# A change to a kernel

A Trainium2 kernel in Tile. Each change is traced through the code before it is run; then its result is given, and at the end why.

## The inputs

From the reference program:

~~~python
D_MODEL = 1024
BATCH = 1
SEQ = 512
DEPTH = 2
GRID_W = 64
CTX_LEN = 256
HEAD_DIM = 64
BRANCH_W = 256
N_BRANCH = 4
A_Q_HEADS = 4
A_KV_HEADS = 2
D_Q_HEADS = 4
D_KV_HEADS = 2
FNET_GROUPS = 4
SGU_GROUPS = 4
GROUP_W = 64
CHUNK = 128
Q_BLOCK = 128
WINDOW = 128
ROPE_BASE = 10000.0
EPS = 1e-6
KV_W = 128
IN_SIZES = (BRANCH_W, KV_W, KV_W, BRANCH_W,
            BRANCH_W, KV_W, KV_W, BRANCH_W,
            BRANCH_W, BRANCH_W,
            BRANCH_W, BRANCH_W, BRANCH_W)
IN_W = 9 * BRANCH_W + 4 * KV_W
CHUNK_2 = 64
ROPE_THETA = 10000.0
NORM_EPS = 1e-6
F32 = jnp.float32
SSM_HEAD_DIM = 64
SSM_HEADS = D_MODEL // SSM_HEAD_DIM
SSM_INNER = SSM_HEADS * SSM_HEAD_DIM
SSM_STATE = 128
SSM_GROUPS = 2
CONV_WIDTH = 4
SSM_CONV_CH = SSM_INNER + 2 * SSM_GROUPS * SSM_STATE
DIFF_HEAD_DIM = 64
DIFF_HEADS = D_MODEL // (2 * DIFF_HEAD_DIM)
DIFF_WIDTH = DIFF_HEADS * 2 * DIFF_HEAD_DIM
EVEN_SIZES = (SSM_INNER, SSM_CONV_CH, SSM_HEADS, DIFF_WIDTH, DIFF_WIDTH, DIFF_WIDTH)
def setup_inputs(seed=0):
    out = dict(first_inputs(seed))
    for name, value in second_inputs(seed + 1).items():
        if name != "x":
            out[name + "_2"] = value
    return out
def setup_inputs(seed=0):
    import zlib
    import numpy as np
    out = dict(_drawn_inputs(seed))
    spreads = {}
    factors = {'ctx': 3.239,
     'norm_w': 6.703,
     'qn_a': 8.0,
     'kn_a': 8.0,
     'qn_d': 8.0,
     'kn_d': 8.0,
     'sink_d': 8.0,
     'b_sp': 8.0,
     'b_merge': 8.0,
     'norm_mix_2': 20.873,
     'ev_conv_b_2': 58.688,
     'ev_d_skip_2': 200.0,
     'ev_gate_norm_2': 64.0,
     'ev_subln_2': 64.0,
     'od_lam_re_2': 64.0,
     'od_lam_im_2': 37.272,
     'od_log_step_2': 42.32,
     'od_b_re_2': 54.544,
     'od_b_im_2': 54.12,
     'od_c_re_2': 53.008,
     'od_c_im_2': 54.224,
     'od_d_skip_2': 64.0,
     'od_b_glu_2': 200.0,
     'od_q_norm_2': 200.0,
     'od_kv_norm_2': 200.0,
     'norm_ffn_2': 34.674,
     'norm_final_2': 186.497,
     'ev_lambdas_2': 3.704}
    for name, (base, spread) in spreads.items():
        noise = np.random.default_rng([zlib.crc32(name.encode()), seed]).standard_normal(out[name].shape)
        drawn = base * np.exp(spread * noise) if base else spread * noise
        out[name] = jnp.asarray(drawn.astype(out[name].dtype))
    for name, factor in factors.items():
        out[name] = (out[name] * factor).astype(out[name].dtype)
    return out
~~~

## The kernel

This version passes the check below. Parts that the changes do not touch are left out, as marked.

~~~python
import itertools
import math
from contextlib import ExitStack, nullcontext
import numpy as np
import concourse.bass as bass
import concourse.tile as tile
from concourse import mybir
F32 = mybir.dt.float32
F32R = mybir.dt.float32r
BF16 = mybir.dt.bfloat16
I32 = mybir.dt.int32
AF = mybir.ActivationFunctionType
ALU = mybir.AluOpType
AX = mybir.AxisListType
PSUM = bass.MemoryType.PSUM
P = 128
# ... lines 17 to 82 left out
class Kern:
    def __init__(self, ctx, tc, I, out, dbg=None):
        self.tc, self.I, self.out, self.dbg = tc, I, out, dbg or {}
        nc = self.nc = tc.nc
        self.V, self.S, self.G, self.T = nc.vector, nc.scalar, nc.gpsimd, nc.tensor
        self.uid = 0
        self.nb, self.hbm, self.ad = {}, {}, {}
# ... lines 90 to 94 left out
        self.wp = pool("wp", 2)
        self.sm = pool("sm", 3)
        self.mm = pool("mm", 2, space=PSUM)
        self.tp = pool("tp", 2, space=PSUM)
        self.banks, self.turn = [(self.mm, "mm")] * 2, 0
        self.urgent = False
    def tl(self, pool, shape, dt=F32, tag="t", bufs=None):
        self.uid += 1
        kw = {} if bufs is None else {"bufs": bufs}
        return pool.tile(list(shape), dt, name=f"{tag}_{self.uid}", tag=tag, **kw)
    def mt(self):
        self.turn += 1
        pool, tag = self.banks[self.turn % len(self.banks)]
        return self.tl(pool, [P, 512], F32, tag)
# ... lines 109 to 113 left out
    def pool(self, st, name, bufs=1, **k):
# ... lines 115 to 122 left out
    def setup(self):
        nc, I = self.nc, self.I
# ... lines 125 to 140 left out
        self.l0p = self.pool(self.st0, "l0", side="right")
# ... lines 142 to 146 left out
        self.toks = [self.load_tok(self.l0p, 0)]
        self.vec_cols(0)
    def setup1(self):
        nc, I = self.nc, self.I
# ... lines 151 to 157 left out
    def setup_cols(self):
# ... lines 159 to 162 left out
        self.G.tensor_copy(mb[:, 0, :], self.ident)
        self.G.tensor_copy(mb[:, 1:3, :], self.mk)
# ... lines 165 to 180 left out
        ps = self.tl(self.tp, [P, 512], F32, "tp")
# ... lines 182 to 186 left out
    def wload(self, src, kt, n, pool=None, tag="w"):
        if pool is None:
            raw, hi, lo = (self.tl(self.wp, [P, kt, n], t, "w" + m) for t, m in ((F32, "raw"), (F32R, "hi"), (F32R, "lo")))
        else:
            raw = self.tl(pool, [P, kt, n], F32, tag + "raw", bufs=1)
            hi, lo = (self.tl(pool, [P, kt, n], F32R, tag + m, bufs=2) for m in ("hi", "lo"))
        if not isinstance(src, list):
            self.nc.sync.dma_start(raw, src)
        else:
            for i, s in enumerate(src):
                self.nc.sync.dma_start(raw[:, :, i * n // len(src):(i + 1) * n // len(src)], s)
        h = (kt + 1) // 2
        with self.tc.high_priority() if self.urgent else nullcontext():
            for a, b, e in ((0, h, self.V), (h, kt, self.G)):
                self.S.copy(hi[:, a:b], raw[:, a:b])
                e.tensor_tensor(lo[:, a:b], raw[:, a:b], hi[:, a:b].bitcast(F32), ALU.subtract)
        return hi, lo
    def mm3(self, ps, lh, ll, rh, rl, first, last):
        self.T.matmul(ps, lh, rh, start=first, stop=False)
        self.T.matmul(ps, lh, rl, start=False, stop=False)
        self.T.matmul(ps, ll, rh, start=False, stop=last)
    def fm(self, ps, w, c0, act, n, m=P, first=True, last=True):
        kt = len(act)
        for k in range(kt):
            self.mm3(ps, w[0][:, k, c0:c0 + m], w[1][:, k, c0:c0 + m], act[k][0][:, :n], act[k][1][:, :n],
                     first and k == 0, last and k == kt - 1)
    def tm(self, ps, w, c0, n, act, t0, m=P, first=True, last=True):
        kt = len(act)
        for k in range(kt):
            self.mm3(ps, act[k][0][:, t0:t0 + m], act[k][1][:, t0:t0 + m], w[0][:, k, c0:c0 + n],
                     w[1][:, k, c0:c0 + n], first and k == 0, last and k == kt - 1)
    def split(self, hi, lo, src, n=None, eng=None):
        self.S.copy(hi, src)
        (eng or self.V).tensor_tensor(lo, src, hi.bitcast(F32), ALU.subtract)
    def rsq(self, src, scale, eps, shape, tag="rsq"):
        V = self.V
# ... lines 223 to 225 left out
        V.tensor_scalar(x, src, scale, eps, ALU.mult, ALU.add)
# ... lines 227 to 229 left out
        for _ in range(3):
# ... lines 231 to 236 left out
        ps = self.tl(self.tp, [P, 512], F32, "tp")
# ... lines 238 to 240 left out
    def add_sq(self, pool, ssq, src, k, tag="sq", bufs=2):
        if k == 0:
            self.S.activation(ssq, src, AF.Square)
            return
        sq = self.tl(pool, [P, src.shape[-1]], F32, tag, bufs=bufs)
        self.S.activation(sq, src, AF.Square)
        (self.V if k == 7 else self.G).tensor_tensor(ssq, ssq, sq, ALU.add)
    def bcast(self, r, nt):
        ps = self.tl(self.tp, [P, 512], F32, "tp")
# ... lines 250 to 253 left out
    def norm_fm(self, tp, xs, n, ssq, w, bias, hi_tag, lo_tag, pool):
# ... lines 255 to 259 left out
        for k in range(8):
# ... lines 261 to 266 left out
            act.append((hi, lo))
            yield
        return act
    def norm_begin(self, w):
        self.nw, self.act = w, []
        self.ssq = self.tl(self.np, [P, 512], F32, "ssq")
    def norm_feed(self, x, pool, tag="sq", bufs=2):
        k = len(self.act)
        hi, lo = self.tl(self.hp, [P, 512], F32R, "hhi"), self.tl(self.hp, [P, 512], F32R, "hlo")
        self.S.activation(hi, x, AF.Copy, scale=self.nw[:, k:k + 1])
        self.V.scalar_tensor_tensor(lo, x, self.nw[:, k:k + 1], hi.bitcast(F32), ALU.mult, ALU.subtract)
        self.act.append((hi, lo))
        self.add_sq(pool, self.ssq, x, k, tag, bufs)
    def norm_units(self):
        pend = []
        n = 0
        while True:
            f = yield
            n += 1
            if f is not None:
                pend.append(f)
# ... lines 288 to 292 left out
            while pend and (f is None or len(pend) > 1):
                pend.pop(0)()
    def silu_c(self):
# ... lines 296 to 299 left out
        self.sT = self.tl(self.cp, [P, 8, 32], F32, "sT")
        self.V.memset(self.sT, 0.0)
        for i in range(2):
            self.V.tensor_scalar(self.sT[:, :, i], t[:, 8 * i:8 * i + 8], 0.5, None, ALU.mult)
    def ada_alloc(self, l):
        ad = self.ad[l] = self.tl(self.cp, [P, 2, 24], F32, f"ada{l}")
        self.nb[l] = {i: (ad[:, i, 8:16], ad[:, i, 0:8], ad[:, i, 16:24]) for i in range(2)}
        hb = self.hbm[l] = self.tl(self.cp, [P, 32], F32, f"hbm{l}")
        self.V.tensor_scalar(hb, self.col("b_merge", l), 0.5, None, ALU.mult)
    def ada(self, l, parts):
        w = self.I["w_ada"][l]
        bad = self.col("b_ada", l)
        ad = self.ad[l]
        ms = [m for m in range(12) if m // 8 in parts]
        def load(m):
            part, k = divmod(m, 8)
            if part == 0:
                src = w[k * P:(k + 1) * P, 0:2048].rearrange("p (a n) -> p a n", a=2)
            else:
                src = w[2 * k * P:2 * (k + 1) * P, 2048:3072].rearrange("(a p) n -> p a n", p=P)
            raw = self.tl(self.wp, [P, 2, 1024], F32, "wraw")
            self.nc.sync.dma_start(raw, src)
            return raw
        ahead = 1
        raws = [load(m) for m in ms[:ahead]]
        ps = None
        for x, m in enumerate(ms):
            if x + ahead < len(ms):
                raws.append(load(ms[x + ahead]))
            raw = raws.pop(0)
            part, k = divmod(m, 8)
            if k == 0:
                ps = self.mt()
            for a in range(2):
                for j in range(2):
                    g, row, n = (2 * a + j, k, 8) if part == 0 else (2 * a + j, 2 * k + a, 4)
                    self.T.matmul(ps[32 * g:32 * g + 32, :], self.sT[:, row, :], raw[:, a, j * 512:(j + 1) * 512],
                                  start=(k == 0), stop=(k == n - 1))
            if m in (7, 11):
                sb = self.tl(self.wp, [P, 512], F32, "wraw")
                self.V.tensor_copy(sb, ps)
                pt = self.tl(self.tp, [P, 512], F32, "tp")
                for b in range(4):
                    self.T.transpose(pt[:, b * P:b * P + P], sb[:, b * P:(b + 1) * P], self.ident)
                ptv = pt.rearrange("p (b r) -> p b r", b=4)
                for i in range(2):
                    for g in range(4):
                        o = 4 * g if part == 0 else 16 + g % 2 * 4
                        dst = ad[:, i, o:o + 4]
                        add = dst if part and g > 1 else bad[:, o:o + 4]
                        self.V.tensor_tensor(dst, ptv[:, :, 32 * g + i], add, ALU.add)
            if m == 7:
                nw = self.col("norm_w", l)
                for i in range(2):
                    self.V.scalar_tensor_tensor(ad[:, i, 8:16], ad[:, i, 8:16], 1.0, nw, ALU.add, ALU.mult)
            yield
    def load_tok(self, pool, which):
        src, nt = (self.I["x"][0], 4) if which == 0 else (self.I["ctx"][0], 2)
        t = self.tl(pool, [P, nt, 1024], F32, f"xtok{which}")
        for a in range(nt):
            self.nc.sync.dma_start(t[:, a], src[a * P:(a + 1) * P])
        return t, nt
    def layer0_norm(self, i, hcp):
        xt, nt = self.toks[i]
        ss = self.tl(self.sm, [P, nt], F32, "l0ss")
        sq = self.tl(self.hp, [P, 1024], BF16, "hhi")
        for t in range(nt):
            self.S.activation(sq, xt[:, t, :], AF.Square, accum_out=ss[:, t:t + 1])
        r = self.rsq(ss, 1.0 / 1024, EPS, [P, nt], "nrm")
        for t in range(nt):
            self.V.tensor_scalar(xt[:, t, :], xt[:, t, :], r[:, t:t + 1], None, ALU.mult)
        n = nt * P
        xn = [self.tl(*((self.xp, [P, 512], F32, "x"), (hcp, [P, 256], F32, "xc"))[i]) for _ in range(8)]
        yield xn, n
        for k in range(8):
            ps = self.tl(self.tp, [P, 512], F32, "tp")
# ... lines 376 to 412 stand in the diff
        pt = self.tl(self.tp, [P, 512], F32, "tp")
        for b in range(4):
            self.T.transpose(pt[:, b * P:b * P + P], sb[:, b * P:(b + 1) * P], self.ident)
# ... lines 416 to 479 stand in the diff
                (self.S.copy if br else self.V.tensor_copy)(kvt[br][:, tt, :], pss[tt][:, 256 * br:256 * br + 256])
        return acts, ap, [(t[:, :, 0:128], t[:, :, 128:256]) for t in kvt]
    def block1(self):
        for l in range(2):
            self.layer(l, self.bst, self.hcp)
    def win(self, l, c0, n=256):
        return self.wload(self.I["w_in"][l][:, c0:c0 + n].rearrange("(k p) n -> p k n", p=P), 8, n)
    def layer(self, l, bst, hcp):
        nc, V, S, G, T, I = self.nc, self.V, self.S, self.G, self.T, self.I
        full = l == 0
        ls = ExitStack()
        if not full:
            yp = self.pool(ls, "y1", 8)
        asx = ExitStack()
        ex = ExitStack()
        self.lend(ex)
# ... lines 496 to 502 stand in the diff
            self.setup_cols()
            self.setup2_load()
            self.vst.close()
            self.st0.close()
        else:
            nb = self.nb[1]
            acts, qp, kvs = self.proj_kv(l, asx, self.gc, self.norm_fm(
                self.l1p, self.x, 512, self.ssqs[0], nb[0][0], nb[0][1], "hhi", "hlo", self.hp))
            self.l1st.close()
            bst.close()
            self.np = self.pool(self.ctx, "np", side="right")
        NS = [512, 256]
        streams = (0, 1) if full else (0,)
        if full:
            yx = [self.tl(self.xp, [P, 512], F32, "x") for _ in range(8)]
            yc = [self.tl(hcp, [P, 256], F32, "xc") for _ in range(8)]
        else:
            yx = [self.tl(yp, [P, 512], F32, "y1") for _ in range(8)]
            yc = None
        Y = lambda r, j: [(yx[r * 2 + j], 0)] + ([(yc[r * 2 + j], 1)] if full else [])
        s1 = ExitStack()
        p1 = self.pool(s1, "p1")
        wsp = self.tl(p1, [P, 4, P], F32, "wsp")
        nc.gpsimd.dma_start(wsp, I["w_sp"][l].rearrange("g p q -> p g q"))
        bsp = self.tl(p1, [1, 512], F32, "bsp")
        nc.gpsimd.dma_start(bsp, I["b_sp"][l].rearrange("g p -> (g p)").unsqueeze(0))
        ps = self.tl(self.tp, [P, 512], F32, "tp")
        for g in range(4):
            T.transpose(ps[:, g * P:(g + 1) * P], wsp[:, g, :], self.ident)
        wspT = self.tl(p1, [P, 512], F32, "wspT")
        S.copy(wspT, ps)
        hds = [self.run(self.proj_heads(l, 0, acts, full, qp, kvs[0])), None]
        def second():
            hds[1] = yield from self.proj_heads(l, 1, acts, full, qp, kvs[1])
        side = second()
        def beside(n):
            for _ in range(n):
                next(side, None)
        beside(6 if full else 4)
        self.urgent = True
        wcv = self.win(l, 2304)
        nt1 = 6 if full else 4
        v = self.tl(p1, [P, nt1, 256], F32, "sguv")
        for tt in range(nt1):
            i = 0 if tt < 4 else 1
            ps = self.mt()
            self.tm(ps[:, :256], wcv, 0, 256, acts[i], tt * P if i == 0 else (tt - 4) * P)
# ... lines 550 to 553 left out
        for j in range(2):
            for i in streams:
                ps = self.mt()
                self.fm(ps[:, :NS[i]], wcu, j * P, acts[i], NS[i])
                S.activation(u[i][j], ps[:, :NS[i]], AF.Gelu)
                beside(2)
        for j in range(2):
            for i in streams:
                ps = self.mt()
# ... lines 563 to 583 left out
        for j in range(2):
            for i in streams:
                ps = self.mt()
                self.fm(ps[:, :NS[i]], wbf, j * P, acts[i], NS[i])
                S.copy(fT[i][j], ps[:, :NS[i]])
                beside(4)
        for _ in side:
            pass
        side = self.heads_T(0, 0, hds, tr, full, tkp)
        ps = self.tl(self.tp, [P, 512], F32, "tp")
# ... lines 594 to 597 left out
        G.memset(bd, 0.0)
# ... lines 599 to 602 left out
        pss, g1s = {}, {}
# ... lines 604 to 615 left out
        def tokens(m):
# ... lines 617 to 619 left out
            if t == 0:
                pss[i] = [[self.mt() for _ in range(2)] for _ in range(2)]
            g1, fc = g1s.pop(m)
            for j in range(2):
                for s in range(2):
                    T.matmul(pss[i][j][s][:, :nh], g1[:, j, s * P:(s + 1) * P], fc[:, s, :], start=(t == 0), stop=(t == nt - 1))
            if t < nt - 1:
                return
            for j in range(2):
                y = Y(2, j)[i][0]
                fe = self.tl(p1, [P, 257], F32, "fe")
                S.copy(fe[:, :nh], pss[i][j][0][:, :nh])
                V.tensor_tensor(y[:, :nh], fe[:, :nh], pss[i][j][1][:, :nh], ALU.add)
                V.tensor_tensor(y[:, nh:], fe[:, nh - 2:0:-1], pss[i][j][1][:, nh - 2:0:-1], ALU.subtract)
# ... lines 634 to 639 left out
        at = self.pool(s2, "at", 2, space=PSUM)
        ni = 12 if full else 8
        def gates(rs, pool, tag, bufs, steps):
            for r, c0 in rs:
                w = self.win(l, c0)
                for j in range(2):
                    for i in reversed(streams):
                        n = NS[i]
                        ps = self.mt()
                        for k in range(8):
                            self.mm3(ps[:, :n], w[0][:, k, j * P:(j + 1) * P], w[1][:, k, j * P:(j + 1) * P], *acts[i][k],
# ... lines 651 to 657 left out
                        G.tensor_tensor(y, y, t, ALU.mult)
                        yield
        early, late = ((3, 2560), (2, 1792)), ((0, 512), (1, 1280))
        if full:
            self.ada_alloc(1)
            others = self.every(itertools.chain(self.ada(0, (1,)), self.ada(1, (0, 1))), 2)
# ... lines 664 to 666 left out
        for _ in side:
            pass
# ... lines 669 to 671 left out
        for f in fills:
            for _ in f[3]:
                pass
# ... lines 675 to 685 left out
        def splits():
            for r in (3, 2, 0, 1):
                for j in range(2):
                    for i in reversed(streams):
                        hi = self.tl(mp, [P, NS[i]], F32R, f"yhi{i}")
                        lo = self.tl(mp, [P, NS[i]], F32R, f"ylo{i}")
                        self.split(hi, lo, Y(r, j)[i][0], eng=G)
# ... lines 693 to 695 left out
        for _ in gates(late, mp, "mt{}", 2, False):
            next(side, None)
            for _ in range(1 if full else 2):
                next(sp)
        for _ in side:
            pass
# ... lines 702 to 704 left out
        def merged(i, d):
            hi = self.tl(mp, [P, NS[i]], F32R, f"yhi{i}")
            lo = self.tl(mp, [P, NS[i]], F32R, f"ylo{i}")
            src = (yx, yc)[i][d]
            S.activation(hi, src, AF.Copy, scale=0.25)
            V.scalar_tensor_tensor(lo, src, 0.25, hi.bitcast(F32), ALU.mult, ALU.subtract)
            mact[i][d] = hi, lo
        wm, wb = I["w_merge"][l], I["w_br"][l].rearrange("r w d -> (r w) d")
        for dp in range(4):
            for r in (3, 2, 0, 1):
                wbc = self.wload(wb[r * 256:(r + 1) * 256, dp * 256:dp * 256 + 256].rearrange("(k p) n -> p k n", p=P),
                                 2, 256, wbp, "wb")
                wmc = self.wload(wm[:, r * 1024 + dp * 256:r * 1024 + dp * 256 + 256]
                                 .rearrange("(k p) n -> p k n", p=P), 8, 256)
                for dd, i in [(dd, i) for dd in range(2) for i in reversed(streams)]:
                    next(side, None)
                    d = dp * 2 + dd
                    n = NS[i]
                    pgt = self.mt()
                    self.fm(pgt[:, :n], wmc, dd * P, acts[i], n)
                    py = self.mt()
                    for k in range(2):
                        hi, lo = yhl[i, 2 * r + k]
                        self.mm3(py[:, :n], wbc[0][:, k, dd * P:(dd + 1) * P], wbc[1][:, k, dd * P:(dd + 1) * P],
                                 hi, lo, k == 0, k == 1)
                    t = self.tl(mp, [P, n], F32, f"mt{i}", bufs=2)
# ... lines 731 to 734 left out
                    else:
                        V.scalar_tensor_tensor(t, t, 1.0, py[:, :n], ALU.add, ALU.mult)
                        (V if r == 1 and dp == 3 else G).tensor_tensor(acc, acc, t, ALU.add)
# ... lines 738 to 743 left out
        for _ in side:
            pass
# ... lines 746 to 755 left out
        for dp in range(4):
            w = self.wload(I["w_out"][l][:, dp * 256:dp * 256 + 256].rearrange("(k p) n -> p k n", p=P), 8, 256)
            for i in reversed(streams):
# ... lines 759 to 763 left out
                for dd in range(2):
                    d = dp * 2 + dd
                    ps = self.mt()
                    ahead = full and d == 7 and i == 0
                    for k in range(8):
                        self.mm3(ps[:, :n], w[0][:, k, dd * P:(dd + 1) * P], w[1][:, k, dd * P:(dd + 1) * P], *mact[i][k], k == 0, k == 7)
                        if ahead and k == 4:
                            next(self.gc)
                    if ahead:
                        next(self.gc)
                        next(self.gc)
# ... lines 775 to 784 left out
                    if full:
                        self.add_sq(mp, self.ssqs[i], xn, d, f"mt{i}")
                    else:
                        self.norm_feed(xn, mp, "mt0")
                    if full and d == 6 and i == 0:
                        nb = self.nb[1][1]
                        self.gc = self.norm_fm(self.l1p, new[1], 256, self.ssqs[1], nb[0], nb[1], "chi", "clo", hcp)
                        next(self.gc)
# ... lines 793 to 799 left out
    def proj_kv(self, l, st, gc, gx):
# ... lines 801 to 805 left out
        w.append(self.win(l, 1024))
        for br in range(2):
            for tt in (4, 5):
                ps = self.mt()
                self.tm(ps[:, :256], w[br], 0, 256, hc, (tt - 4) * P)
                S.copy(kvt[br][:, tt, :], ps[:, :256])
                if br or tt == 5:
                    next(gx)
        hx = self.run(gx)
        for br in range(2):
            pss = [self.mt() for _ in range(4)]
            if br == 0:
                for k in range(8):
                    for tt in range(4):
                        hi, lo = (t[:, tt * P:(tt + 1) * P] for t in hx[k])
                        self.mm3(pss[tt][:, :256], hi, lo, w[br][0][:, k, :], w[br][1][:, k, :], k == 0, k == 7)
            for tt in range(4):
                if br:
                    self.tm(pss[tt][:, :256], w[br], 0, 256, hx, tt * P)
                S.copy(kvt[br][:, tt, :], pss[tt][:, :256])
        return [hx, hc], ap, [(t[:, :, 0:128], t[:, :, 128:256]) for t in kvt]
    def proj_heads(self, l, br, acts, full, ap, kv):
        nc, V, S, G, T, I = self.nc, self.V, self.S, self.G, self.T, self.I
# ... lines 829 to 832 left out
        wqk = self.tl(ap, [P, 2, 64], F32, "wqk")
# ... lines 834 to 837 left out
        for tt in range(ntt if full else 4):
            ps = self.mt()
            if tt < 4:
                self.tm(ps[:, :256], w, 0, 256, acts[0], tt * P)
            else:
                self.tm(ps[:, :256], w, 0, 256, acts[1], (tt - 4) * P)
            S.copy(q[:, tt, :], ps[:, :256])
            yield
        for half, src, nh, tts in ((0, q, 4, ntt if full else 4), (1, k, 2, ntt)):
            tab = self.tl(ap, [P, 2, 4, 64], F32, "tab")
            wh = wqk[:, half, :]
            G.tensor_tensor(tab[:, 0], rc, wh.unsqueeze(1).to_broadcast([P, 4, 64]), ALU.mult)
            w5 = wh.rearrange("p (a u d) -> p a u d", a=2, u=2)
            o5, r5 = (x.rearrange("p t (a u d) -> p t a u d", a=2, u=2) for x in (tab[:, 1], rs))
            for a in range(2):
                for u in range(2):
                    G.tensor_tensor(o5[:, :, a, u, :], r5[:, :, a, u, :],
# ... lines 855 to 857 left out
            for tt in range(tts):
                sq = self.tl(ap, [P, 256], F32, "hsq")
                S.activation(sq[:, :w], src[:, tt, :], AF.Square)
                V.tensor_reduce(ss[:, tt * nh:(tt + 1) * nh], sq[:, :w].rearrange("p (h d) -> p h d", d=64), AX.X, ALU.add)
                x = src[:, tt, :].rearrange("p (h d) -> p h d", d=64)
                if tt >= 4:
                    G.tensor_tensor(x, x, wh.unsqueeze(1).to_broadcast([P, nh, 64]), ALU.mult)
                else:
# ... lines 866 to 868 left out
                    for u in range(2):
                        G.tensor_tensor(t5[:, :, :, u, :], x5[:, :, :, 1 - u, :],
# ... lines 871 to 877 left out
            for tt in range(tts):
                x = src[:, tt, :].rearrange("p (h d) -> p h d", d=64)
# ... lines 880 to 883 left out
    def heads_T(self, br, kv, hds, tr, full, ap):
        V, S, T = self.V, self.S, self.T
        q, k, _ = hds[br]
        kk = self.tl(ap, [P, 2, 768], F32R, "tk", bufs=2)
        for t0, t1_ in ((0, 4), (4, 6)):
# ... lines 889 to 893 left out
            self.split(a[0:64, 0], a[0:64, 1], ps[0:64, :n])
# ... lines 895 to 897 left out
        for h in (2 * kv, 2 * kv + 1):
# ... lines 899 to 908 left out
            tq.append(t)
        tr[br, kv] = tq, kk[:, 0], kk[:, 1]
    def attn1(self, l, hds, tr, Y, full, ap, at, fills):
        nc, V, S, G, T = self.nc, self.V, self.S, self.G, self.T
# ... lines 913 to 915 left out
        def scores(m):
            br, i, pair, qi, j = items[m]
            for f in fills:
                first, last, rate, gen, done = f
# ... lines 920 to 923 left out
                elif m >= first:
                    for _ in range(rate):
                        next(gen, None)
            tq, kh, kl = tr[br, pair]
            if i == 1:
                segs, c0 = [(512, 512, 256, ())], 512
            elif br == 0:
                segs, c0 = [(0, 0, 512, ()), (512, 512, 256, ())], 0
            else:
                b0, b1 = max(qi - 1, 0), min(qi + 2, 4)
                nl = (b1 - b0) * P
                c0 = 512 - nl
                mk = []
                if b0 < qi:
                    mk.append((c0, self.mb_prev))
                if b1 > qi + 1:
                    mk.append((512 - P, self.mb_next))
                segs = [(c0, b0 * P, nl, mk), (512, 512, 256, ())]
# ... lines 942 to 945 left out
            for pc, kc, w, mk in segs:
                T.matmul(sc[:, pc:pc + w], tq[j][:, q0:q0 + P], kh[:, kc:kc + w], start=True, stop=False)
                T.matmul(sc[:, pc:pc + w], tq[j][:, q0:q0 + P], kl[:, kc:kc + w], start=False, stop=not mk)
                for x, (mc, mask) in enumerate(mk):
# ... lines 950 to 954 left out
            V.tensor_reduce(mx, sc[:, c0:c1], AX.X, ALU.max, negate=True)
# ... lines 956 to 958 left out
            S.activation(e[:, c0:c1], sc[:, c0:c1], AF.Exp, bias=mx, accum_out=st["sum"][:, qi, j:j + 1])
            st[m] = (e, kts, st["sum"])
        def transposes(m):
            e, kts, sums = st[m]
            pt = self.tl(ap, [P, 6, P], F32, "pt", bufs=4)
            for g0 in range(0, len(kts), 4):
                grp = kts[g0:g0 + 4]
                tp = self.tl(self.tp, [P, 512], F32, "tp")
                for x, (pc, _) in enumerate(grp):
# ... lines 968 to 971 left out
        def values(m):
            br, i, pair, qi, _ = items[m]
            if qi == 0:
                st["po"] = self.mt()
# ... lines 976 to 978 left out
            for x, (_, kt) in enumerate(kts):
# ... lines 980 to 986 left out
    def normalised(self, out, po, sums, nq, pool, tag, bufs=None):
# ... lines 988 to 997 left out
    def run(self, gen):
        while True:
            try:
                next(gen)
# ... lines 1002 to 1004 left out
        for _ in gen:
# ... lines 1006 to 1012 left out
class Kern2(Kern):
    def sincos(self, pool, ang, shape, sin_out, cos_out, tag):
        V = self.V
        tl = lambda n: self.tl(pool, shape, F32, tag + n, bufs=1)
# ... lines 1017 to 1057 left out
        V = self.V
# ... lines 1059 to 1063 left out
        hi = 0.693359375
# ... lines 1065 to 1073 left out
    def rope_tables(self, tp):
        V, I = self.V, self.I
# ... lines 1076 to 1087 left out
        for c, s, h, src in ((self.c2, self.s2, 32, slice(None)), (self.c3, self.s3, 16, slice(0, 32, 2))):
            yield
            for u in range(2):
                V.tensor_copy(c[:, :, u * h:(u + 1) * h], cs[:, :, src])
            V.tensor_scalar(s[:, :, 0:h], sn[:, :, src], -1.0, None, ALU.mult)
            V.tensor_copy(s[:, :, h:2 * h], sn[:, :, src])
    def rope_tm(self, pool, x, nh, half, cs, sn, out, tag):
        V, G = self.V, self.G
        d = 2 * half
        t = self.tl(pool, [P, 4, nh, d], F32, tag)
        for u in range(2):
            o, i = slice(u * half, u * half + half), slice((1 - u) * half, (2 - u) * half)
            G.tensor_tensor(t[:, :, :, o], x[:, :, :, i], sn[:, :, o].unsqueeze(2).to_broadcast([P, 4, nh, half]), ALU.mult)
        V.tensor_tensor(x, x, cs.unsqueeze(2).to_broadcast([P, 4, nh, d]), ALU.mult)
        V.tensor_tensor(out, x, t, ALU.add)
    def wsrc(self, w, c0, n, k0=0, kt=8):
        return w[k0 * P:(k0 + kt) * P, c0:c0 + n].rearrange("(k p) n -> p k n", p=P)
    def residual(self, act, w, k0=0, scale=None, feed=None, pool=None):
        kt = len(act)
        V = self.V
        for dp in range(4):
            wc = self.wload(self.wsrc(w, dp * 256, 256, k0, kt), kt, 256)
            for dd in range(2):
                ps = self.mt()
# ... lines 1112 to 1115 left out
                else:
# ... lines 1117 to 1120 left out
                    self.G.tensor_tensor(x, x, t, ALU.add)
# ... lines 1122 to 1131 left out
        V = self.V
# ... lines 1133 to 1139 left out
        V = self.V
# ... lines 1141 to 1155 left out
    def even(self):
        nc, V, S, G, T, I = self.nc, self.V, self.S, self.G, self.T, self.I
# ... lines 1158 to 1160 left out
        next(units)
# ... lines 1162 to 1169 left out
        at = self.pool(ds, "dat", 3, space=PSUM)
        pop = self.pool(ds, "dpo", 1, space=PSUM)
        qkv, hT, st = {}, {}, {}
        def proj(g):
            raws = []
            for c0 in (2576, 3600):
                raw = self.tl(dp, [P, 4, 4, 64], F32, "draw", bufs=4)
                wc = self.wload(self.wsrc(w, c0 + 256 * g, 256), 8, 256)
                for tt in range(4):
                    ps = self.mt()
                    self.tm(ps[:, :256], wc, 0, 256, act, tt * P)
                    units.send(lambda tt=tt, ps=ps, raw=raw: S.activation(
                        raw[:, tt].rearrange("p h d -> p (h d)"), ps[:, :256], AF.Copy, scale=self.rx[:, tt:tt + 1]))
                    yield
                raws.append(raw)
            units.send(None)
            q, k = raws
# ... lines 1187 to 1189 left out
            wc = self.wload(self.wsrc(w, 4624 + 256 * g, 256), 8, 256)
            for tt in range(4):
                ps = self.mt()
# ... lines 1193 to 1201 left out
        def head(hd, part):
# ... lines 1203 to 1208 left out
            self.split(kk[0:64, 0], kk[0:64, 1], ps[0:64])
# ... lines 1210 to 1216 left out
            hT.setdefault(hd, []).append((t, kk[:, 0], kk[:, 1]))
        def gates(chunks, pool, tmp, steps):
            for ch in chunks:
                wc = self.wload(self.wsrc(w, 256 * ch, 256), 8, 256)
                for j in range(2):
                    ps = self.mt()
                    for k in range(8):
                        self.mm3(ps, wc[0][:, k, j * P:(j + 1) * P], wc[1][:, k, j * P:(j + 1) * P], *act[k], k == 0, k == 7)
# ... lines 1225 to 1231 left out
                    z.append(zt)
                    yield
        def scores(m):
            hd, qi = divmod(m, 4)
            if qi == 0 and hd % 2 == 0:
                for _ in fill[0]:
                    pass
# ... lines 1239 to 1243 left out
            for part, (tq, kh, kl) in enumerate(hT[hd]):
# ... lines 1245 to 1253 left out
                es.append(e)
            st[m] = es
            st["s", m] = st["sum"]
            for _ in range(2):
                next(fill[0], None)
# ... lines 1259 to 1276 left out
        def values(m):
            hd, qi = divmod(m, 4)
            vg = qkv[hd // 2][2]
            if qi == 0:
                st["po"] = self.tl(pop, [P, 512], F32, "dpo")
# ... lines 1282 to 1290 left out
            G.tensor_tensor(sq, on, on, ALU.mult)
            st["on", hd] = on, sq
        def norms(m):
# ... lines 1294 to 1296 left out
            r0 = self.tl(self.sm, [P, 4], F32, "dr0")
            V.reciprocal(r0, st["s", m][:, 0, :])
            V.tensor_tensor(ss, ss, r0, ALU.mult)
            V.tensor_tensor(ss, ss, r0, ALU.mult)
            r = self.rsq(ss, 1.0 / P, EPS, [P, 4], "dr")
            V.tensor_tensor(r, r, r0, ALU.mult)
            V.tensor_tensor(on, on, r.unsqueeze(2).to_broadcast([P, 4, P]), ALU.mult)
        def outputs(m):
# ... lines 1305 to 1310 left out
            yb.append(y)
        fill = [proj(0)]
        for _ in fill[0]:
            pass
        nlam, sub = self.lam[:, 0:1], self.lam[:, 1:2]
        self.pipeline(32, ((scores, 0, 1), (combine, 1, 1), (transposes, 2, 1), (values, 3, 1), (norms, 4, 4), (outputs, 6, 4)))
# ... lines 1317 to 1326 left out
        for b in cvb:
            G.memset(b[:, 0:3], 0.0)
        for ch in range(6):
            wc = self.wload(self.wsrc(w, 1024 + 256 * ch, 256), 8, 256)
# ... lines 1331 to 1346 left out
        ps = self.mt()
# ... lines 1348 to 1356 left out
        for _ in gates((1, 2, 3), xsp, (cvp, [P, 512], F32, "cth"), False):
# ... lines 1358 to 1385 left out
        for _ in side:
# ... lines 1387 to 1396 left out
        for _ in self.residual(ya, I["ev_w_out_2"][0], 0, scale=factor, feed=rp, pool=rp):
# ... lines 1398 to 1401 left out
        nc, V, S, I = self.nc, self.V, self.S, self.I
# ... lines 1403 to 1435 left out
    def ssd(self, mp, m1, xs, bT, cT, dt, z, side, done):
        nc, V, S, G, T, I = self.nc, self.V, self.S, self.G, self.T, self.I
# ... lines 1438 to 1440 left out
        ps = self.tl(self.tp, [P, 512], F32, "tp")
# ... lines 1442 to 1526 left out
    def ffn(self, i, last):
        nc, V, S, G, T, I = self.nc, self.V, self.S, self.G, self.T, self.I
# ... lines 1529 to 1561 left out
        xt, nw, ssq, sqs = [], [], [], {}
        if last:
            xt = [self.tl(self.hp, [P, 512], F32, "hhi") for _ in range(8)]
            nw = [self.tl(self.hp, [P, 512], F32, "hlo") for _ in range(2)]
# ... lines 1566 to 1578 left out
        for dp in range(3 if last else 4):
            pss = [self.mt() for _ in range(2)]
# ... lines 1581 to 1591 left out
        if last:
            for th in range(2):
                c = slice(256 * th, 256 * th + 256)
                pss = [self.mt() for _ in range(2)]
                order = chunks if th == 0 else chunks[::-1]
                for n, (k0, kt) in enumerate(order):
# ... lines 1598 to 1600 left out
                    for j in range(2):
                        self.fm(pss[j][:, :256], wcs[k0], j * P, [(h[:, c], l[:, c]) for h, l in a[k0:k0 + kt]], 256,
                                first=n == 0, last=n == 2)
# ... lines 1604 to 1623 left out
class Kern3(Kern2):
    def cmul(self, eng, pool, shape, are, aim, bre, bim, ore, oim, tag, conj=False):
# ... lines 1626 to 1642 left out
    def s5_alloc(self):
        dp = self.ctx.enter_context(self.tc.tile_pool(name="s5d", bufs=1, space=bass.MemoryType.DRAM))
# ... lines 1645 to 1648 left out
    def s5_coef(self, pool):
        nc, V, S, G, T, I = self.nc, self.V, self.S, self.G, self.T, self.I
# ... lines 1651 to 1661 left out
        ps = self.tl(self.tp, [P, 512], F32, "tp")
# ... lines 1663 to 1703 left out
        for ub in range(4):
# ... lines 1705 to 1758 left out
            for u in range(4):
                for o in range(2):
                    r0 = 64 * (u % 2) + 32 * o
# ... lines 1762 to 1768 left out
    def odd(self):
        nc, V, S, G, T, I = self.nc, self.V, self.S, self.G, self.T, self.I
# ... lines 1771 to 1801 left out
        for ch, (c0, n) in enumerate(((512, 256), (768, 256), (1024, 160))):
# ... lines 1803 to 1877 left out
        ps = self.tl(self.tp, [P, 512], F32, "tp")
        for tt in range(4):
# ... lines 1880 to 1927 left out
        first = [heads(0), heads(1)]
        for tt, _ in enumerate(up(0)):
# ... lines 1930 to 1937 left out
        at = self.pool(as_, "mat", 3, space=PSUM)
        pop = self.pool(as_, "mpo", 1, space=PSUM)
# ... lines 1940 to 1943 left out
        def scores(m):
            pr, qi, j = m // 8, m // 2 % 4, m % 2
# ... lines 1946 to 1971 left out
        def values(m):
            pr, qi = m // 8, m // 2 % 4
# ... lines 1974 to 1995 left out
        for _ in range(3):
# ... lines 1997 to 2004 left out
        for pb in range(2):
# ... lines 2006 to 2008 left out
            pss = [self.mt() for _ in range(2)]
            for u in range(4):
                for ri in range(3):
                    for o, g2 in ((0, 0), (1, 1), (0, 1), (1, 0)):
                        g = g2 * 16 + o * 8 + pb * 4 + u
                        dst = pss[o][64 * g2:64 * g2 + 64, u * P:(u + 1) * P]
# ... lines 2015 to 2048 left out
        for _ in range(4):
# ... lines 2050 to 2066 left out
        for _ in side:
            pass
        self.norm_begin(self.col("norm_ffn_2", 1))
        for _ in self.residual(yc, I["od_w_out_2"][0], 0, feed=gp):
# ... lines 2071 to 2081 left out
def program(tc, I, out, dbg=None):
# ... lines 2083 to 2091 left out
def kernel(**inputs):
# ... lines 2093 to 2097 left out
    I = {n: nc.dram_tensor(f"in_{n}", a.shape, mybir.dt.from_np(a.dtype), kind="ExternalInput").ap()
# ... lines 2099 to 2104 left out
~~~

## The check

Each version is built for the chip and then run in the instruction-level simulator with its race detector on. The run must end, and the outputs must be finite and agree with the reference within bounds. A version can fail by a data race, a semaphore race, a deadlock, NaN or inf, wrong values, a read of memory that it has not written, or a refusal by the build. The simulator fills memory that was never written with NaN and refuses most reads of bytes that still belong to an earlier tile. Tile gives a tile its slot at its first write; tiles of one tag take their slots in the order in which the code first writes them, while other ready work may be reordered; a deadlock over slots is found when the kernel is built. The race detector takes semaphore waits and drains, with what follows from them, as order. Queue order serves between TensorE's matmuls and transposes, except in the row-tile case below; on another engine it does not order a compute instruction's write after an earlier compute instruction's read, whatever the distance. It also counts as data races, when nothing orders them, two engines on one PSUM bank and 32-partition quadrant, reads included; two matmuls from different row tiles of one tiling mode into one bank and quadrant; and two Pool instructions in which different Q7 cores both read or both write the same 16 partitions, the cores being counted from each operand's start partition. A wait on an engine's compute instruction covers its earlier compute instructions. Most reads of SBUF or PSUM bytes last written under another tensor's name are refused, padding included.

## Change 1, to the kernel above

~~~diff
--- before.py
+++ after.py
@@ -376,37 +376,41 @@
             for t in range(nt):
                 self.T.transpose(ps[:, t * P:(t + 1) * P], xt[:, t, k * P:(k + 1) * P], self.ident)
             (self.S.copy if k % 2 else self.V.tensor_copy)(xn[k], ps[:, :n])
-            if k == 3:
+            if k in (1, 3):
                 yield
         yield
-    def ada0(self, h, pool):
-        w = self.I["w_ada"][0][:, 0:2048].rearrange("p (a h n) -> p a h n", a=2, h=2)[:, :, h, :]
+    def ada0(self, k0, nk, pool):
+        w = self.I["w_ada"][0][:, 0:2048].rearrange("p (a n) -> p a n", a=2)[:, :, k0 * P:(k0 + nk) * P]
+        n = nk * P
         bad, nw = self.col("b_ada", 0), self.col("norm_w", 0)
         ad = self.ad[0]
-        def load(k):
-            raw = self.tl(pool, [P, 2, 512], F32, "ada", bufs=4)
-            self.nc.sync.dma_start(raw, w[k * P:(k + 1) * P])
-            return raw
         raws = []
-        if h == 0:
-            for k in (0, 2):
-                raw = self.tl(self.wp, [P, 2, 2, 512], F32, "wraw")
-                for r in range(2):
-                    self.nc.sync.dma_start(raw[:, r], w[(k + r) * P:(k + r + 1) * P])
-                    raws.append(raw[:, r])
-        n0 = len(raws)
-        raws += [load(k) for k in range(n0, n0 + 4)]
+        def load(per, slot, tag, bufs=None):
+            raw = self.tl(slot, [P, per, 2, n], F32, tag, bufs=bufs)
+            for r in range(per):
+                m = len(raws)
+                self.nc.sync.dma_start(raw[:, r], w[m * P:(m + 1) * P])
+                raws.append(raw[:, r])
+        for _ in range(2 if k0 == 0 else 4):
+            if k0 == 0:
+                load(4, self.wp, "wraw")
+            else:
+                load(4 // nk, pool, "ada", 4)
         yield
-        ps = self.mt() if h == 0 else self.tl(self.tp, [P, 512], F32, "tp")
-        for k2 in range(4):
-            for r in range(2):
-                raw = raws.pop(0)
+        ps = self.tl(self.tp, [P, 512], F32, "tp") if k0 else self.mt()
+        step = 8 // nk
+        for m in range(8):
+            raw = raws[m]
+            if nk == 2:
+                self.T.matmul(ps[32 * (m % 4):32 * (m % 4) + 32, :], self.sT[:, m, :], raw.rearrange("p a n -> p (a n)"),
+                              start=(m < 4), stop=(m >= 4))
+            else:
                 for a in range(2):
-                    g = 2 * r + a
-                    self.T.matmul(ps[32 * g:32 * g + 32, :], self.sT[:, 2 * k2 + r, :], raw[:, a, :], start=(k2 == 0), stop=(k2 == 3))
-            if n0 == 0 and k2 < 2:
-                raws += [load(k) for k in (2 * k2 + 4, 2 * k2 + 5)]
-            if k2 < 3:
+                    g = 2 * (m % 2) + a
+                    self.T.matmul(ps[32 * g:32 * g + 32, :], self.sT[:, m, :], raw[:, a, :], start=(m < 2), stop=(m >= 6))
+            if nk == 4 and m < 4:
+                load(1, pool, "ada", 4)
+            if m in (1, 3, 5):
                 yield
         sb = self.tl(pool, [P, 2, 512], F32, "ada", bufs=4)[:, 0]
         self.V.tensor_copy(sb, ps)
@@ -416,64 +420,85 @@
         ptv = pt.rearrange("p (b r) -> p b r", b=4)
         for g in range(4):
             for i in range(2):
-                o = 8 * (g % 2) + 4 * h
-                dst = ad[:, i, o:o + 4]
-                self.V.tensor_tensor(dst, ptv[:, :, 32 * g + i], bad[:, o:o + 4] if g < 2 else dst, ALU.add)
-        o = 4 * h
+                src = ptv[:, :, 32 * g + i]
+                if nk == 2:
+                    src = src.rearrange("p (a k) -> p a k", a=2)
+                    dst, add = (x.rearrange("p (a k) -> p a k", a=2)[:, :, k0:k0 + 2] for x in (ad[:, i, 0:16], bad[:, 0:16]))
+                    first = g == 0
+                else:
+                    o = 8 * (g % 2) + k0
+                    dst, add = ad[:, i, o:o + 4], bad[:, o:o + 4]
+                    first = g < 2
+                self.V.tensor_tensor(dst, src, add if first else dst, ALU.add)
+        o = 8 + k0
         for i in range(2):
-            self.V.scalar_tensor_tensor(ad[:, i, 8 + o:12 + o], ad[:, i, 8 + o:12 + o], 1.0, nw[:, o:o + 4], ALU.add, ALU.mult)
+            self.V.scalar_tensor_tensor(ad[:, i, o:o + nk], ad[:, i, o:o + nk], 1.0, nw[:, k0:k0 + nk], ALU.add, ALU.mult)
     def proj_kv0(self, ada, st, hcp):
         ap = self.pool(st, "qkv")
         kvt = [self.tl(ap, [P, 6, 256], F32, "hkv", bufs=2) for _ in range(2)]
         acts, res = [[], []], []
         norms = [self.layer0_norm(i, hcp) for i in range(2)]
-        def inputs(i, h):
+        parts = ((0, 2), (2, 2), (4, 4))
+        w_kv = lambda r0, r1, c0: self.I["w_in"][0][r0:r1, c0:c0 + 256].rearrange("(k p) n -> p k n", p=P)
+        def inputs(i, p):
             xn, n = res[i]
             a, b, _ = self.nb[0][i]
-            for k in range(4 * h, 4 * h + 4):
+            k0, nk = parts[p]
+            for k in range(k0, k0 + nk):
                 hi, lo = (self.tl((self.hp, hcp)[i], [P, n], F32R, "hc"[i] + m) for m in ("hi", "lo"))
                 self.V.tensor_scalar(xn[k], xn[k], a[:, k:k + 1], b[:, k:k + 1], ALU.mult, ALU.add)
                 self.split(hi, lo, xn[k], eng=self.G if k % 2 else self.V)
                 acts[i].append((hi, lo))
-        def products(i, h):
-            for k in range(4):
+        def products(i, p):
+            k0, nk = parts[p]
+            for k in range(k0, k0 + nk):
                 for tt in ((0, 1, 2, 3), (4, 5))[i]:
-                    hi, lo = (t[:, tt % 4 * P:(tt % 4 + 1) * P] for t in acts[i][4 * h + k])
-                    self.mm3(pss[tt], hi, lo, w[0][:, k, :], w[1][:, k, :], h + k == 0, h == 1 and k == 3)
+                    hi, lo = (t[:, tt % 4 * P:(tt % 4 + 1) * P] for t in acts[i][k])
+                    self.mm3(pss[tt], hi, lo, w[0][:, k % 4, :], w[1][:, k % 4, :], k == 0, k == 7)
                 yield
-        def weights(h):
-            return self.wload([self.I["w_in"][0][512 * h:512 * h + 512, c0:c0 + 256].rearrange("(k p) n -> p k n", p=P)
-                               for c0 in (256, 1024)], 4, 512)
+        raw, *w = (self.tl(self.wp, [P, 4, 512], t, "w" + m) for t, m in ((F32, "raw"), (F32R, "hi"), (F32R, "lo")))
+        def fetch(p):
+            for c, c0 in enumerate((256, 1024)):
+                self.nc.sync.dma_start(raw[:, 2 * p:2 * p + 2, 256 * c:256 * c + 256], w_kv(256 * p, 256 * p + 256, c0))
+        ada1, ada2 = (self.ada0(*parts[p], self.l0p) for p in (1, 2))
         res.append(next(norms[0]))
         next(norms[0])
+        fetch(0)
+        next(ada1)
+        fetch(1)
         for _ in ada:
             pass
-        w = weights(0)
-        self.toks.append(self.load_tok(self.l0p, 1))
+        self.split(w[0][:, 0:2], w[1][:, 0:2], raw[:, 0:2])
         inputs(0, 0)
         pss = [self.mt() for _ in range(6)]
-        ada = self.ada0(1, self.l0p)
-        next(ada)
-        pr = products(0, 0)
-        next(pr)
         next(norms[0])
-        next(pr)
-        next(ada)
+        self.toks.append(self.load_tok(self.l0p, 1))
+        for _ in products(0, 0):
+            next(ada1)
+        for _ in ada1:
+            pass
+        self.split(w[0][:, 2:4], w[1][:, 2:4], raw[:, 2:4], eng=self.G)
+        inputs(0, 1)
+        next(ada2)
+        next(norms[0])
         res.append(next(norms[1]))
         next(norms[1])
+        next(norms[1])
+        for _ in products(0, 1):
+            next(ada2)
         inputs(1, 0)
-        next(ada)
-        for _ in pr:
+        inputs(1, 1)
+        next(norms[1])
+        for _ in products(1, 0):
+            next(ada2, None)
+        for _ in ada2:
             pass
-        next(norms[1])
-        for _ in ada:
+        for _ in products(1, 1):
             pass
-        for _ in products(1, 0):
-            pass
-        w = weights(1)
-        inputs(0, 1)
-        inputs(1, 1)
-        for _ in itertools.chain(products(0, 1), products(1, 1)):
+        w = self.wload([w_kv(512, 1024, c0) for c0 in (256, 1024)], 4, 512)
+        inputs(0, 2)
+        inputs(1, 2)
+        for _ in itertools.chain(products(0, 2), products(1, 2)):
             pass
         for tt in range(6):
             for br in range(2):
@@ -496,7 +521,7 @@
         if l == 0:
             self.silu_c()
             self.ada_alloc(0)
-            ada = self.ada0(0, self.l0p)
+            ada = self.ada0(0, 2, self.l0p)
             next(ada)
             self.setup1()
             acts, qp, kvs = self.proj_kv0(ada, asx, hcp)
~~~

### Trace

1. The hunks, in order.
- `layer0_norm`: `if k in (1, 3): yield` adds one yield after k=1.
- `ada0`: takes `(k0, nk, pool)`. Loads go to `"wraw"` for k0=0 and to `"ada"` (bufs 4) in `pool` for k0>0. The accumulator `ps` is `mt()` for k0=0 and a `"tp"` tile otherwise. For nk=2 the four row groups hold m%4.
- `ada0` tail: `dst` and `add` become `(a k)` views for nk=2, and the scale slice is `nk` wide.
- `proj_kv0`: three parts (0,2), (2,2), (4,4); one `raw`, hi, lo from `wp`; `fetch(0)`, `fetch(1)`; `ada1` and `ada2` in `self.l0p`; a new order of calls.
- `layer`: `ada = self.ada0(0, 2, self.l0p)`.

2. Generator counts. `layer0_norm` now yields at `yield xn, n`, after k=1, after k=3 and at the end, which is four. For norms[0] there are `res.append(next(...))`, `next`, `next` (before `load_tok`) and `next` (after `next(ada2)`), so four. For norms[1] there are one, two more, and one after `inputs(1, 1)`, also four. `inputs(0, 0)` uses k=0,1, ready after the second call, and `inputs(0, 1)` uses k=2,3, ready after the third. `inputs(0, 2)` comes after the fourth. No StopIteration and no early read: closed.

3. Arithmetic of the nk=2 product. n=256, and `raw[:, r]` is [P,2,256], flattened to 512 columns. m=0..3 write partitions 0, 32, 64, 96 with start=True; m=4..7 write the same groups with stop=True. Each group is a separate quadrant, and the Trainium skill says `first_mm` clears only the bank in the quadrants that are written, so the groups do not erase one another. The 512 columns fill one bank. After the transposes `ptv[:, b, 32*g + i]` has b = 2a + k, so the view `"p (a k) -> p a k"` matches `ad[:, i, 0:16]` viewed as a=2, k=8 and cut to `k0:k0 + 2`. The four groups are summed: g=0 adds the bias and the rest add `dst`. That is the right sum.

4. The nk=4 branch: m even goes to groups 0,1 and m odd to groups 2,3. start at m<2 and stop at m>=6 give each group four products. `load(1, pool, "ada", 4)` at m=0..3 supplies raws[4..7] before m=4 reads them. Fifth to eighth loads wait for tiles that m=0..3 release, and nothing of the same tag stands between. Closed.

5. `"wraw"`. `ada0(0,2)` does `load(4, self.wp, "wraw")` twice: [P,4,2,256] F32 is 8192 bytes, the same as [P,2,1024]. `wp` has 2 buffers. The third, `raw` of `proj_kv0`, is first written by `fetch(0)`, ahead of the reads of the first tile in `for _ in ada`. Could that lock? The slot frees after m=0..3 of `ada`, whose inputs are the already traced loads, `self.sT` and a `mt()` bank. None of these needs `raw`, and other ready work may pass the waiting DMA. By itself this closes.

6. `"ada"` in `self.l0p`, 4 slots, in order of first write. `next(ada1)` runs `ada0(2, 2, self.l0p)` up to its first yield. `for _ in range(2 if k0 == 0 else 4)` with `load(4 // nk, pool, "ada", 4)` makes four tiles, each [P,2,2,256] F32 = 4096 bytes, each written by DMA. They take all four slots: A1, A2, A3, A4. The DMA sources are DRAM, so nothing delays them.

7. Next comes `for _ in ada: pass`, which runs m=0..7 of `ada0(0,2)` and then `sb = self.tl(pool, [P, 2, 512], F32, "ada", bufs=4)[:, 0]`. `pool` is `self.l0p` here as well, from `self.ada0(0, 2, self.l0p)`. So `sb` is the fifth tile of the tag, first written by `self.V.tensor_copy(sb, ps)`. It needs one of A1..A4 to be released. A tag's tiles are first written in code order, so `sb` cannot go ahead of the loads.

8. Who releases A1? Its readers are m=0 and m=1 of `ada1`: `self.T.matmul(ps[32 * (m % 4):..., :], self.sT[:, m, :], raw.rearrange(...))`. These are traced after `inputs(0, 0)`, in `for _ in products(0, 0): next(ada1)`. Could they be moved ahead of `sb`? Their inputs are A1, `self.sT` and an accumulator. For k0=2, `ps = self.tl(self.tp, [P, 512], F32, "tp") if k0 else self.mt()` takes a `"tp"` tile, so the order of that tag decides.

9. Order of first writes in `"tp"` (2 slots): norms[0] k=0 and k=1; then, in the tail of `ada`, `pt = self.tl(self.tp, [P, 512], F32, "tp")`, written by `self.T.transpose(pt[:, b * P:b * P + P], sb[:, b * P:(b + 1) * P], self.ident)`; then norms[0] k=2 and k=3; then `ps` of `ada1`, at its m=0. So `ps` of `ada1` is first written after `pt` of `ada`, even though a slot may stand free.

10. The circle is therefore: `sb` waits for the release of one of A1..A4; A1 is released by `ada1` m=0,1 (A2..A4 by later m); those write `ps` of `ada1`, which comes behind `pt` of `ada` in `"tp"`; the first write of `pt` reads `sb`. A data route closes it too: `inputs(0, 0)` reads `self.nb[0][0]`, the columns that `ada` fills from `pt`. No other reader can release an `"ada"` slot. Was the old order free of this? There the first `next(ada)` loaded k=4..7 into the four slots, and `sb` came after their own matmuls in the same generator; the second `ada0` loaded only after `for _ in ada`. So yes.

11. Remaining places. `ada2` starts only after `for _ in ada1: pass`, so its four loads come behind `sb` of `ada1`; no second circle. `products` for stream 1 uses `w[0][:, k % 4]`: parts 0 and 1 read k=0..3 of the first weights, and `w = self.wload(...)` rebinds before part 2, when all generators of the first weights are spent. `self.split(..., eng=self.G)` reads SBUF only, which Pool may. `fetch(0)` writes raw[:, 0:2] and `fetch(1)` raw[:, 2:4], both before their splits.

12. Weighing. The only fault found is the slot cycle between `"ada"` and `"tp"`, raised by `next(ada1)` ahead of `for _ in ada`. It depends on no timing: the four loads, the fifth tile and the tag order are fixed by the code, so the scheduler runs out of ready work while building. Forecast: a deadlock over slots, found at build time, before any value is computed.

Verdict before the run: it deadlocks (chance of passing: 4 in 100).

### Result

The version deadlocked.

~~~text
DeadlockException: Deadlock detected!
Tile ada_57_240 (needed by I-241, InstTensorCopy from kernel.py::416) is waiting for a slot of tag 'ada' of pool 'l05' (bufs=4); all of that tag's slots are held by ada_52_217, ada_53_220, ada_54_223, ada_55_226.
Tile tab_194_974 (needed by I-975, InstTensorTensor from kernel.py::874) is waiting for a slot of tag 'tab' of pool 'qkv31' (bufs=1); all of that tag's slots are held by tab_179_904.
Tile wqk_210_1044 (needed by I-1045, InstDMACopy from kernel.py::859) is waiting for a slot of tag 'wqk' of pool 'qkv31' (bufs=1); all of that tag's slots are held by wqk_169_737.
Tile whi_171_741 (needed by I-744, InstTensorCopy from kernel.py::201) is waiting for a slot of tag 'whi' of pool 'wp' (bufs=2); all of that tag's slots are held by whi_124_557, whi_35_167.
Tile wraw_220_1211 (needed by I-1214, InstDMACopy from kernel.py::194) is waiting for a slot of tag 'wraw' of pool 'wp' (bufs=2); all of that tag's slots are held by wraw_170_740, wraw_211_1047.
If the tiles on a line above must be live at the same time, raise bufs= for their tag or give some of them another tag.
  line 2126, in kernel: with tile.TileContext(nc) as tc:
~~~

## Trying a fix

Step 10 found this circle: `ada_57_240`, needed by the copy at line 416, is its `sb`; `ada_52_217`, `ada_53_220`, `ada_54_223` and `ada_55_226` are A1 to A4. The message's other tags are later waits. For k0=0, `sb` needs a slot outside `"ada"`.

~~~diff
--- before.py
+++ after.py
@@ -413,5 +413,6 @@
             if m in (1, 3, 5):
                 yield
-        sb = self.tl(pool, [P, 2, 512], F32, "ada", bufs=4)[:, 0]
+        slot, tag, bufs = (pool, "ada", 4) if k0 else (self.wp, "wraw", None)
+        sb = self.tl(slot, [P, 2, 512], F32, tag, bufs=bufs)[:, 0]
         self.V.tensor_copy(sb, ps)
         pt = self.tl(self.tp, [P, 512], F32, "tp")
~~~

With `sb` of the first part in `"wraw"`, it follows two loads and `raw` of `proj_kv0`. The matmuls of `ada` release both load slots without `ada1`, so `raw` and `sb` get them; `pt` then frees the later tiles. The 4096 bytes fit in an 8192-byte slot, so no space is added. Later parts free their own `"ada"` slots. The main risk is a second fault in the reordered norm and product calls, hidden until now; their counts close. Chance of passing: 85 in 100.

The patched version passed the check.

The passing run confirms that the wait of `sb` for an `"ada"` slot was the fault and that the check finds no second one; the patched version was not run on a chip. The message does not name `"tp"`, so that link of the circle rests on the check's rule for tags and on the printed order. The patch cures the fault and keeps the early loads. The later weights load shares `"wraw"` with `sb`, whose slot the transposes free. A slot outside `"ada"` was one way and not a need: the message also offers a higher `bufs`, and by the same count a fifth `"ada"` buffer, which was not tried, would hold `sb`. That the message's other tags are "later waits" rested partly on left-out lines; the pass fits it.

## Why change 1 failed

The deciding rule is stated with the check: tiles of one tag are first written in code order. A slot standing free in `"tp"` therefore does not let a later tile of that tag pass an earlier one.

Before the change, the second `ada0` loaded only after `for _ in ada`, and the first call's `sb` followed matmuls that freed its own `"ada"` slots.

On a chip. The build stops while the instructions are being ordered, so no program exists and nothing reaches a chip.

The trace in hindsight. Steps 6 to 10 decided it, and steps 6 to 9 hold.

Step 10 has one false claim: "A data route closes it too". `inputs(0, 0)` does read what `ada` fills from `pt`, but the matmuls of `ada1` read only `self.sT` and their `raw` tiles, so no data dependence leads from `inputs(0, 0)` to the release of A1. Only the order of tag `"tp"` closes the circle.

The patched version passed, which bears out step 5 on the wait of `raw` in `"wraw"` and step 11's claim that `ada2` makes no second circle.

To carry over. When loads are moved ahead of other code that takes tiles of their tag, count the tag's slots against that code's remaining tiles, and check whether the readers that would free the held slots depend on the waiting tile, by data or by the order of another tag.
